# A change to a kernel

A Trainium2 kernel in raw Bass. Each change is traced through the code before it is run; then its result is given, and at the end why.

## The inputs

From the reference program:

~~~python
D_MODEL = 1024
BATCH = 1
SEQ = 1024
DEPTH = 2
GRID_W = 64
CTX_LEN = 256
HEAD_DIM = 64
CONV_W = 256
CONV_GROUPS = 4
CONV_K = 3
RET_HEADS = 6
RET_W = RET_HEADS * HEAD_DIM
NA_HEADS = 6
NA_W = NA_HEADS * HEAD_DIM
MIX_W = CONV_W + RET_W + NA_W
RET_CHUNK = 128
WIN_H = 8
WIN_W = 16
ROPE_BASE = 10000.0
LN_EPS = 1e-5
DEEPNORM_ALPHA = (2 * DEPTH) ** 0.25
DEEPNORM_BETA = (8 * DEPTH) ** -0.25
PROJ_SPLITS = (RET_W, RET_W, NA_W, NA_W,
               RET_W, RET_W, NA_W, NA_W,
               CONV_W, CONV_W, CONV_W, CONV_W)
PROJ_W = sum(PROJ_SPLITS)
KV_W = 2 * RET_W + 2 * NA_W
F32 = jnp.float32
DEPTH_2 = 1
POOL_WINDOWS = (2, 4, 8, 16)
POOL_GROUPS = len(POOL_WINDOWS)
POOL_WIDTH = D_MODEL // 2
POOL_GROUP_DIM = POOL_WIDTH // POOL_GROUPS
RNN_WIDTH = D_MODEL
RNN_HEADS = 16
RNN_HEAD_DIM = RNN_WIDTH // RNN_HEADS
RNN_CONV = 4
LRU_C = 8.0
D_FF = 3 * D_MODEL
FFN_CONV = 3
PLE_DIM = 256
N_BRANCH = 2
RMS_EPS = 1e-6
IN_POOL = POOL_WIDTH
IN_RNN_X = RNN_WIDTH
def setup_inputs(seed=0):
    out = dict(first_inputs(seed))
    for name, value in second_inputs(seed + 1).items():
        if name != "x":
            out[name + "_2"] = value
    return out
def setup_inputs(seed=0):
    import zlib
    import numpy as np
    out = dict(_drawn_inputs(seed))
    spreads = {}
    factors = {'ctx': 3.256,
     'b_mod': 8.0,
     'conv_b': 51.425,
     'na_rpb': 64.0,
     'ln_g': 3.363,
     'b_rg_gates_2': 46.684,
     'ffn_conv_b_2': 5.164,
     'g_ple_gate_2': 22.815,
     'g_ple_post_2': 11.574,
     'ln_b': 7.24,
     'g_mix_pre_2': 3.297,
     'g_mix_post_2': 3.754,
     'pool_scale_2': 4.236,
     'conv_b_2': 2.668,
     'g_ffn_pre_2': 2.691,
     'g_ffn_post_2': 3.88}
    for name, (base, spread) in spreads.items():
        noise = np.random.default_rng([zlib.crc32(name.encode()), seed]).standard_normal(out[name].shape)
        drawn = base * np.exp(spread * noise) if base else spread * noise
        out[name] = __import__('jax').numpy.asarray(drawn.astype(out[name].dtype))
    for name, factor in factors.items():
        out[name] = (out[name] * factor).astype(out[name].dtype)
    return out
~~~

## The kernel

This version passes the check below. Parts that the changes do not touch are left out, as marked.

~~~python
from contextlib import ExitStack
import numpy as np
import concourse.bass as bass
from concourse import mybir
F32 = mybir.dt.float32
F32R = mybir.dt.float32r
ALU = mybir.AluOpType
ACT = mybir.ActivationFunctionType
AX = mybir.AxisListType
P = 128
D = 1024
KD = D // P
SEQ = 1024
CTX = 256
T1 = CTX + SEQ
NT = T1 // P
NC = CTX // P
HD = 64
PAIRS = 3
# ... lines 20 to 28 stand in the diff
MASKED = -1e30
FF_GROUPS, FF_CHUNKS = 3, 8
L_SLABS = 40
G_RET, G_NA, G_CONV, G_OUT = 0, 12, 24, 32
G_RNN = 2 * L_SLABS
G_RMIX = G_RNN + 16
G_POOL = G_RMIX + 16
G_PMIX = G_POOL + 4
# ... lines 37 to 52 left out
VEC = {}
# ... lines 54 to 66 left out
    TEMPS[_name] = _at
    _at += 8
OUT_TILES = [[(0, 2), (2, 4), (6, 4)], [(2, 2), (4, 3), (7, 3)]]
BACK = [1, 0] + list(range(NT - 1, NC, -1))
# ... lines 71 to 76 stand in the diff
    def count(self):
        return self.n if self.j is None else self.j * self.per + (self.n + self.m)
    def step(self, ins):
        ins.then_inc(self.sem, 1)
        if self.j is None:
            self.n += 1
        else:
            self.m += 1
    def link(self, ins):
        self.step(ins)
        self.eng.wait_ge(self.sem, self.count())
    def enter(self, j, per):
        self.j, self.per, self.m = j, per, 0
    def leave(self, turns):
        assert self.m == self.per, (self.m, self.per)
        self.n += turns * self.per
        self.j = None
def build_kernel(nc, xT, cT, modw, vecs, mats, ropes, rets, bias, s8, s4, s2, rgw, poolw, pooltab, pT, outT):
    V, A, T, G = nc.vector, nc.scalar, nc.tensor, nc.gpsimd
    with ExitStack() as ctx:
        arena = ctx.enter_context(nc.sbuf_tensor("arena", [P, 53208], F32))
        base = 229344 - 53208 * 4
        def at(name, word, shape, dt=F32):
            size = int(np.prod(shape[1:]))
            assert word + size <= 53208, name
            return nc.alloc_sbuf_tensor_at(name, shape, dt, offset=base + 4 * word)
        W_A, W_B, W_C = 0, 2 * KD * T1, 3 * KD * T1
# ... lines 104 to 108 left out
        Y = at("Y", W_B, [P, KD, T1])
        QK = at("QK", W_C, [P, 6, T1])
        Vt = at("Vt", W_C + 6 * T1, [P, NT, 3 * P])
        W_CT = W_C + 6 * T1 + NT * 3 * P
# ... lines 113 to 121 left out
        dtmp = at("dtmp", W_CT + 2304, [P, 6, P])
        qw = [at("qw0", W_CT + 2304, [P, 2, 4 * P]), at("qw1", W_B + 1024, [P, 2, 4 * P])]
        kw = at("kw", W_B, [P, 2, NT, P])
        W_YNA = W_B + 5 * T1
        VT = at("VT", W_YNA, [P, 3, T1])
# ... lines 127 to 137 stand in the diff
        xin = at("xin", W_C, [P, KD, T1])
        stage = at("stage", W_C + 8 * T1, [P, 3, T1])
        y_sum = stage[:, 2, :]
# ... lines 141 to 173 left out
        st = at("st", w + 232, [P, 2, 8])
# ... lines 175 to 177 left out
        ident, ones, blk = cm[:, 0, :], cm[:, 1, :], cm[:, 2, :]
        def vcol(name, i, n=1):
            o, size = VEC[name]
            assert i + n <= size
            return vec[:, o + i:o + i + n]
        ps = ctx.enter_context(nc.psum_tensor("ps", [P, 8 * 512], F32))
        BANK = 512
        x_saved = nc.dram_tensor("x_saved", [KD, P, T1], F32).ap()
        sems = {}
        def sem(name):
            sems[name] = ctx.enter_context(nc.semaphore(name))
            return sems[name]
        raw_loaded = [sem("raw_loaded0"), sem("raw_loaded1")]
        zero_set = sem("zero_set")
        hi_done, split_done = sem("hi_done"), sem("split_done")
        slab_done, evac_done = sem("slab_done"), sem("evac_done")
        const_in, x_in, mod_in = sem("const_in"), [sem(f"x_in{i}") for i in range(4)], [sem(f"mod_in{i}") for i in range(8)]
        modring_in = [sem("modring_in0"), sem("modring_in1")]
        cact_ready, mod_used = sem("cact_ready"), sem("mod_used")
        sp_tmp, sp_hi, sp_lo = sem("sp_tmp"), sem("sp_hi"), sem("sp_lo")
        dve_step, act_step = sem("dve_step"), sem("act_step")
        tab_in, rot_ready, rope_done = sem("tab_in"), sem("rot_ready"), sem("rope_done")
        vt_ready, vt_used = sem("vt_ready"), sem("vt_used")
        kt_ready, kt_used = sem("kt_ready"), sem("kt_used")
        lg_ready, dtab, wtab = sem("lg_ready"), sem("dtab"), sem("wtab")
        u_ready, state_ready = sem("u_ready"), sem("state_ready")
        qw_ready = sem("qw_ready")
        sc_ready, sd_ready, o_ready, o_used = sem("sc_ready"), sem("sd_ready"), sem("o_ready"), sem("o_used")
# ... lines 206 to 216 stand in the diff
                                                               sem("std_ready"))
        diff_ready, xn_ready = sem("diff_ready"), sem("xn_ready")
        sq_added, y_added = sem("sq_added"), sem("y_added")
        rnn_xc, rnn_gates, rnn_act, rnn_m2, rnn_mult = (sem("rnn_xc"), sem("rnn_gates"), sem("rnn_act"),
                                                                  sem("rnn_m2"), sem("rnn_mult"))
        mix_used, pool_d, pool_ps = sem("mix_used"), sem("pool_d"), sem("pool_ps")
        ff_conv, ff_gelu, acc_used, out_ready, out_done = (sem("ff_conv"), sem("ff_gelu"),
# ... lines 224 to 234 stand in the diff
                sp.dma_start(raw[s][:, :k * P], array[bass.ds(place, 1)].rearrange("a p n -> p (a n)"))\
                    .then_inc(raw_loaded[s], 16)
            for i in range(0, 8, 2):
                sp.dma_start(modfirst[:, 2 * i:2 * i + 2, :], modw[2 * i:2 * i + 2].rearrange("a p n -> p a n"))\
                    .then_inc(mod_in[i], 16)
            load(0, 0, s8, 0, KD)
            load(1, 1, s8, 1, KD)
# ... lines 242 to 248 stand in the diff
                        sp.wait_ge(split_done, j * 2 + (g0 + s - 1))
                        load(None, s, array, j * step + place, k)
            for n in range(KD):
                sp.wait_ge(out_ready, n + 1)
                sp.dma_start(outT[n], B2[:, n, :]).then_inc(out_done, 16)
            sp.wait_ge(out_done, 16 * KD)
        @block.gpsimd
        def _(pool):
# ... lines 257 to 259 left out
            def split(s, k, g):
                n = k * P
                G.tensor_tensor(w_hi[s][:, :n], raw[s][:, :n], zero.to_broadcast([P, n]), ALU.add).then_inc(hi_done, 1)
# ... lines 263 to 265 left out
            def weighted_queries(l):
                pool.wait_ge(wtab, l + 1)
                for p in range(PAIRS):
                    q = o_groups(l, p)
                    for i, (n0, cnt) in enumerate(OUT_TILES[l]):
                        if i == 1:
                            pool.wait_ge(u_ready, 2 * (3 * l + p) + 2)
                        elif q + i:
                            pool.wait_ge(o_ready, q + (1 if i else 0))
                        qs = QK[:, 3 + p, n0 * P:(n0 + cnt) * P].rearrange("p (t f) -> p t f", f=P)
                        for d in range(2):
# ... lines 277 to 283 stand in the diff
                        split(s, KD, s)
                lo = 1 if g0 == 0 else 0
                with pool.Fori(lo, pairs) as j:
                    for s, k in ((0, k0), (1, k1)):
                        g = j * 2 + (g0 + s)
                        pool.wait_ge(raw_loaded[s], j * 16 + (8 * g0 + 16))
                        pool.wait_ge(slab_done, g - 1)
# ... lines 291 to 293 left out
        FULL = [(0, 0, 512), (512, 512, 512), (1024, 1024, 256)]
        XONLY = [(CTX, 0, 512), (CTX + 512, 512, 512)]
        XPART = [(CTX, CTX, 512 - CTX), (512, 512, 512), (1024, 1024, 256)]
# ... lines 297 to 301 left out
        def _(pe):
            def slab(g, s, hi, lo, k_n, segs, slot, ready=None, first=False, between=None):
# ... lines 304 to 307 left out
                for k in range(k_n):
                    if ready is not None:
                        pe.wait_ge(sp_lo, ready + k + 1)
                    kk = slice(k * P, (k + 1) * P)
                    for wt, xx, n in ((w_hi, hi, 0), (w_hi, lo, 1), (w_lo, hi, 2)):
                        for t0, c0, size in segs:
                            last = T.matmul(ps[:, o + c0:o + c0 + size], wt[s][:, kk], xx[:, k, t0:t0 + size],
# ... lines 315 to 339 left out
            for l in range(2):
# ... lines 341 to 425 left out
                for p in range(PAIRS):
# ... lines 427 to 430 left out
                    for d in range(2):
                        for x, n in enumerate(BACK if d else range(NT - 1)):
                            b = 3 * d * BANK + x * P
                            last = T.matmul(ps[:, b:b + P], kw[:, d, n, :], Vt[:, n, p * P:(p + 1) * P],
# ... lines 435 to 462 left out
                slab(g0 + G_NA + 6, 0, h_hi, h_lo, KD, part, 3)
                pe.wait_ge(evac_done, g0 + G_NA + 6)
                transpose_values(18 * l + 9)
                slab(g0 + G_NA + 7, 1, h_hi, h_lo, KD, part, 3)
                with pe.Fori(1, 3) as j:
# ... lines 468 to 538 stand in the diff
                            if k == 1:
                                pe.wait_ge(evac_done, j * 2 + (g0 + G_CONV + s))
                            if k in (1, 3, 5):
# ... lines 542 to 547 left out
                pe.wait_ge(evac_done, g0 + L_SLABS)
                pe.wait_ge(y_added, l + 1)
                for t0, c0, size in segs:
                    last = T.matmul(ps[:, c0:c0 + size], ones, y_sum[:, t0:t0 + size], start=True, stop=True)
                last.then_inc(stat_ready, 1)
                for k in range(KD):
                    pe.wait_ge(stat_sq, 8 * l + k + 1)
                    for t0, c0, size in segs:
                        last = T.matmul(ps[:, 3 * BANK + c0:3 * BANK + c0 + size], ones, stage[:, k % 2, t0:t0 + size],
# ... lines 557 to 559 left out
            def sumsq(base_k):
                for k in range(KD):
                    sq = T2[:, k % 2, :] if base_k == 16 else C2[:, 8 + k, :]
                    pe.wait_ge(stat_sq, {16: 16, 25: 32, 34: 48}[base_k] + k + 1)
                    for t0, c0, size in SEC:
                        last = T.matmul(ps[:, 4 * BANK + c0:4 * BANK + c0 + size], ones, sq[:, t0:t0 + size],
                                        start=(k == 0), stop=(k == KD - 1))
                    last.then_inc(stat_used, 1)
            def sumsq_added(m, total):
                pe.wait_ge(sq_added, m)
                for t0, c0, size in SEC:
                    last = T.matmul(ps[:, 4 * BANK + c0:4 * BANK + c0 + size], ones, total[:, t0:t0 + size],
# ... lines 572 to 622 left out
        def _(act):
# ... lines 624 to 648 left out
            for l in range(2):
# ... lines 650 to 657 left out
                def evac_part(g, dst, func=ACT.Copy, scale=1.0):
                    evac(g, dst[:, skip:], T1 - skip, 3, func, scale, skip)
# ... lines 660 to 695 left out
                A.activation(gch[:], lgl[:, 12:18], ACT.Exp, scale=float(P)).then_inc(wtab, 1)
                evac_values(18 * l)
                for p in range(PAIRS):
                    for i, (n0, cnt) in enumerate(OUT_TILES[l]):
                        act.wait_ge(o_ready, o_groups(l, p) + i + 1)
                        b = (i % 2) * BANK
# ... lines 702 to 712 stand in the diff
                        if HN_AT[l][u] == 8:
                            taken(0, QK)
                        act.wait_ge(hn_diff, c + 1)
                        A.activation(hn_tmp[:, 0, c0:c0 + size],
                                     QK[:, bass.ds(j + 3, 1), c0:c0 + size].rearrange("p a n -> p (a n)"), ACT.Square)\
                            .then_inc(hn_sq, 1)
                        if HN_AT[l][u] == 6:
                            taken(0, QK)
                        act.wait_ge(hn_var, c + 1)
# ... lines 722 to 800 stand in the diff
                            act.wait_ge(mod_used, MOD_FIRST + 8 + m - 5)
                        act.dma_start(modring6[:, m % 6, :], modw[MOD_FIRST + 8 + m]).then_inc(mod_in[m % 6], 16)
                for m in range(6):
# ... lines 804 to 813 left out
                cs = xcols(l)
# ... lines 815 to 836 left out
                if l == 0:
                    for k in range(KD):
                        act.wait_ge(sp_tmp, TEMPS["h1"] + k + 1)
                        A.activation(h_hi[:, k, :], xin[:, k, :], ACT.Copy).then_inc(sp_hi, 1)
                        own.link(A.activation(Y[:, k, :], Y[:, k, :], ACT.Identity, scale=vcol("lng0", k),
                                              bias=vcol("lnb0", k)))
# ... lines 843 to 968 left out
        def _(dve):
# ... lines 970 to 1021 left out
            for l in range(2):
# ... lines 1023 to 1041 left out
                V.tensor_scalar(wk[:, 0:6], lgl[:, 0:6], vcol("cols", 0), None, ALU.mult)
                V.tensor_scalar(wk[:, 6:12], lgl[:, 6:12], vcol("cols", 1), None, ALU.mult).then_inc(dtab, 1)
# ... lines 1044 to 1048 left out
                for p in range(PAIRS):
# ... lines 1050 to 1063 left out
                    def decayed(i):
# ... lines 1065 to 1068 left out
                        for a in range(2):
                            b = (6 + a) * BANK
                            last = V.tensor_tensor(SD[i % 2][:, a, :cnt * P].rearrange("p (t f) -> p t f", f=P),
# ... lines 1072 to 1075 left out
                    for d in range(2):
                        dve.wait_ge(u_ready, 2 * (3 * l + p) + d + 1)
                        for x in range(NT - 1):
                            for a in range(2):
# ... lines 1080 to 1083 left out
                                else:
                                    ins = V.scalar_tensor_tensor(ST[r, d, x, r], ST[r, d, x - 1, r],
# ... lines 1086 to 1096 left out
                with dve.Fori(0, PAIRS) as j:
                    own.enter(j, 2 * nu)
                    for u, (c0, size) in enumerate(HN_SEGS[l]):
                        c = j * nu + (9 * l + u)
                        o = QK[:, bass.ds(j + 3, 1), c0:c0 + size].rearrange("p a n -> p (a n)")
                        y = Y[:, bass.ds(j + 2, 1), c0:c0 + size].rearrange("p a n -> p (a n)")
                        dve.wait_ge(hn_mean, c + 1)
                        V.tensor_tensor(o, o, ps[:, 6 * BANK:6 * BANK + size], ALU.subtract).then_inc(hn_diff, 1)
                        dve.wait_ge(hn_std, c + 1)
                        own.link(V.reciprocal(hn_tmp[:, 1, c0:c0 + size], hn_tmp[:, 1, c0:c0 + size]))
# ... lines 1107 to 1170 stand in the diff
                    dve.wait_ge(evac_done, ge + 2)
                    if c == 0:
                        if l == 0:
# ... lines 1174 to 1202 left out
                for n in range(KD):
# ... lines 1204 to 1206 left out
                    if n:
                        dve.wait_ge(xn_ready, 8 * l + n + 1)
                        ins = V.tensor_tensor(y_sum[:, cs], Y[:, 0, cs] if n == 1 else y_sum[:, cs], Y[:, n, cs], ALU.add)
# ... lines 1210 to 1372 left out
def constants():
    f = np.float32
    ident = np.eye(P, dtype=f)
# ... lines 1376 to 1392 left out
    row, col = (t // GRID_W).astype(f), (t % GRID_W).astype(f)
# ... lines 1394 to 1396 left out
    for g in range(4):
        tab[g] = 1.0 / np.minimum(np.arange(16) + 1, 2 << g)
    pooltab = np.tile(tab.reshape(1, 64), (P, 1))
    cols = np.stack([P - 1 - i, i], 1).astype(f)
    eps = np.tile(np.array([[LN_EPS, RMS_EPS]], f), (P, 1))
# ... lines 1402 to 1423 stand in the diff
    a = {k: np.asarray(v) for k, v in inputs.items()}
    mats, rets, ropes, pooltab, cols, eps = constants()
    xall = np.concatenate([a["ctx"][0], a["x"][0]], 0)
    xT = xall.T.reshape(KD, P, T1)
# ... lines 1428 to 1453 left out
    parts = []
# ... lines 1455 to 1470 left out
    s8 = np.concatenate(parts)
# ... lines 1472 to 1484 left out
    for name, v in arrays.items():
        v = np.ascontiguousarray(v)
        ins[name] = v
        args.append(nc.dram_tensor(name, v.shape, F32, kind="ExternalInput").ap())
    args.append(nc.dram_tensor("outT", (KD, P, SEQ), F32, kind="ExternalOutput").ap())
# ... lines 1490 to 1493 left out
~~~

## The check

Each version is built for the chip and then run in the instruction-level simulator with its race detector on. The run must end, and the outputs must be finite and agree with the reference within bounds. A version can fail by a data race, a semaphore race, a deadlock, NaN or inf, wrong values, a read of memory that it has not written, or a refusal by the build. The simulator fills memory that was never written with NaN and refuses most reads of bytes that still belong to an earlier tile.

## Change 1, to the kernel above

~~~diff
--- before.py
+++ after.py
@@ -20,9 +20,9 @@
 GRID_W, WIN_H, WIN_W = 64, 8, 16
 ROWS = SEQ // GRID_W
 QT = SEQ // P
-KEYT = 5
-LOC = KEYT * P
+LOC = 3 * P
 KEYS = LOC + CTX
+BLK_W = P // ROWS
 ALPHA = 4.0 ** 0.25
 LN_EPS, RMS_EPS = 1e-5, 1e-6
 LRU_C = 8.0
@@ -71,6 +71,17 @@
 STATE_AT = [lambda n: n - 1, lambda n: 0 if n == 0 else NT - n]
 def o_groups(layer, pair):
     return 3 * (3 * layer + pair)
+def key_blocks(t, a):
+    if t >= QT:
+        return [(x, LOC + x * P if a == 0 else x * P) for x in range(NC)]
+    tiles = [NC + b for b in range(max(t - 1, 0), min(t + 2, QT))]
+    if a == 0:
+        return ([(n, LOC - (len(tiles) - x) * P) for x, n in enumerate(tiles)]
+                + [(x, LOC + x * P) for x in range(NC)])
+    return [(x, x * P) for x in range(NC)] + [(n, CTX + x * P) for x, n in enumerate(tiles)]
+def key_span(t, a):
+    cols = [c for _, c in key_blocks(t, a)]
+    return min(cols), max(cols) + P
 class Chain:
     def __init__(self, eng, sem):
         self.eng, self.sem, self.n, self.j, self.per, self.m = eng, sem, 0, None, 0, 0
@@ -127,11 +138,10 @@
         ST = at("ST", W_YNA, [P, 2, NT, P])
         SD = [at("SD0", W_YNA + 2 * T1, [P, 2, 4 * P]), at("SD1", W_B, [P, 2, 4 * P])]
         hn_tmp = at("hn_tmp", W_B, [P, 2, T1])
-        biasb = at("biasb", W_CT, [P, 2, 2, LOC])
-        Sb = [at("Sb0", W_CT + 4 * LOC, [P, KEYS]), at("Sb1", W_B + KEYS, [P, KEYS])]
-        PT = at("PT", W_B, [P, KEYS])
-        QZ = at("QZ", W_B + 2 * KEYS, [P, 2, 2, P])
-        OS = at("OS", W_B + 2 * KEYS + 512, [P, 2, P])
+        B_SLOT = 2 * LOC + CTX
+        biasb = at("biasb", W_CT, [P, 2, B_SLOT])
+        PT = at("PT", W_CT + 2 * B_SLOT, [P, 2, KEYS])
+        Sb = at("Sb", W_B, [P, 2, 2, KEYS])
         ev = at("ev", W_C, [P, 4, T1])
         convu = at("convu", W_C + 4 * T1, [P, T1 + 4])
         convo = at("convo", W_C + 5 * T1 + 8, [P, T1 + 2])
@@ -206,11 +216,10 @@
         hn_mean, hn_diff, hn_sq, hn_var, hn_std, hn_done = (sem("hn_mean"), sem("hn_diff"), sem("hn_sq"),
                                                             sem("hn_var"), sem("hn_std"), sem("hn_done"))
         bias_in = [sem("bias_in0"), sem("bias_in1")]
-        qz_ready, s_ready, nm_ready = sem("qz_ready"), sem("s_ready"), sem("nm_ready")
+        s_ready, nm_ready = sem("s_ready"), sem("nm_ready")
         p_ready, pt_ready, pt_dve, pt_act = sem("p_ready"), sem("pt_ready"), sem("pt_dve"), sem("pt_act")
-        rinv_ready, pv_ready, os_ready, ot_ready, ot_used = (sem("rinv_ready"), sem("pv_ready"), sem("os_ready"),
-                                                             sem("ot_ready"), sem("ot_used"))
-        qz_clear = sem("qz_clear")
+        rinv_ready, pv_ready, y_used = sem("rinv_ready"), sem("pv_ready"), sem("y_used")
+        ctx_clear = sem("ctx_clear")
         conv_done = sem("conv_done")
         xr_in, xs_out = sem("xr_in"), sem("xs_out")
         stat_sq, stat_used, stat_ready, std_ready = (sem("stat_sq"), sem("stat_used"), sem("stat_ready"),
@@ -224,11 +233,24 @@
                                                                     sem("acc_used"), sem("out_ready"), sem("out_done"))
         block = ctx.enter_context(nc.Block())
         CUTS = (0, 14, L_SLABS + 14, G_PMIX)
-        RUNS = [(g, (CUTS[i + 1] - g) // 2, (s8, g, 2), (s8, g + 1, 2), KD, KD) for i, g in enumerate(CUTS[:3])] + [
+        BIAS_CUTS = (0, G_CONV + 4, L_SLABS + G_CONV + 4, G_PMIX)
+        def runs(cuts):
+            return [(g, (cuts[i + 1] - g) // 2, (s8, g, 2), (s8, g + 1, 2), KD, KD) for i, g in enumerate(cuts[:3])] + [
                 (G_PMIX, 8, (s8, S8_GP, 1), (s4, 0, 1), KD, 4),
                 (G_WO, 40, (s8, S8_WO, 2), (s8, S8_WO + 1, 2), KD, KD),
                 (G_PLEP, 4, (s2, 0, 2), (s2, 1, 2), 2, 2),
                 (G_PLEG, 4, (s8, S8_PLEG, 2), (s8, S8_PLEG + 1, 2), KD, KD)]
+        def na_tiles(l):
+            return QT + (NC if l == 0 else 0)
+        def na_unit(l, j, t):
+            return (0 if l == 0 else PAIRS * na_tiles(0)) + j * na_tiles(l) + t
+        def bias_number(l, j, t):
+            return (PAIRS * l + j) * QT + t
+        def load_bias(eng, l, j, t):
+            b = bias_number(l, j, t)
+            eng.dma_start(biasb[:, b % 2, :], bias[b]).then_inc(bias_in[b % 2], 16)
+        def by_blocks(x):
+            return x.rearrange("p (b r c) -> p r b c", r=ROWS, c=BLK_W)
         @block.sync
         def _(sp):
             def load(g, s, array, place, k):
@@ -242,7 +264,19 @@
             for i in range(0, 4, 2):
                 sp.dma_start(Y[:, 2 * i:2 * i + 2, :], xT[2 * i:2 * i + 2].rearrange("k p t -> p k t"))\
                     .then_inc(x_in[i], 16)
-            for g0, pairs, a0, a1, k0, k1 in RUNS:
+            def biases(l):
+                for j in range(PAIRS):
+                    for t in range(QT):
+                        if j == 0 and t < 2:
+                            continue
+                        before = na_unit(l, j, t - 2) if t >= 2 else na_unit(l, j, 0) - (2 - t if l else 1)
+                        if t == 0 and l == 0:
+                            before = na_unit(l, j - 1, QT - 2)
+                        sp.wait_ge(nm_ready, 2 * before + 2)
+                        load_bias(sp, l, j, t)
+            for g0, pairs, a0, a1, k0, k1 in runs(BIAS_CUTS):
+                if g0 in BIAS_CUTS[1:3]:
+                    biases(BIAS_CUTS.index(g0) - 1)
                 lo = 1 if g0 == 0 else 0
                 with sp.Fori(lo, pairs) as j:
                     for s, (array, place, step), k in ((0, a0, k0), (1, a1, k1)):
@@ -277,7 +311,7 @@
                             last = G.tensor_tensor(qw[i % 2][:, d, :cnt * P].rearrange("p (t f) -> p t f", f=P), qs,
                                                    WQ[:, d, p, :].unsqueeze(1).to_broadcast([P, cnt, P]), ALU.mult)
                         last.then_inc(qw_ready, 1)
-            for g0, pairs, a0, a1, k0, k1 in RUNS:
+            for g0, pairs, a0, a1, k0, k1 in runs(CUTS):
                 if g0 == 0:
                     for s in range(2):
                         pool.wait_ge(raw_loaded[s], 16)
@@ -468,71 +502,69 @@
                     for s in range(2):
                         slab(j * 2 + (g0 + G_NA + 6 + s), s, h_hi, h_lo, KD, part, 3)
                 pe.wait_ge(evac_done, g0 + G_NA + 12)
-                tiles = QT + (NC if l == 0 else 0)
-                per = 2 * tiles
-                ub = 0 if l == 0 else 3 * 2 * (QT + NC)
-                with pe.Fori(0, PAIRS) as j:
-                    def scores(i):
-                        u = j * per + (ub + i)
-                        s, (t, a) = i % 2, divmod(i, 2)
-                        pe.wait_ge(qz_ready, u + 1)
-                        if i >= 2:
-                            pe.wait_ge(p_ready, u - 1)
-                        rows = QZ[:, t % 2, a, :]
-                        o = 2 * s * BANK
-                        if t < QT:
-                            k0 = CTX + min(max(t - 2, 0), QT - KEYT) * P
-                            T.matmul(ps[:, o:o + 512], rows, QK[:, bass.ds(j, 1), k0:k0 + 512], start=True, stop=True)
-                            T.matmul(ps[:, o + 512:o + LOC], rows, QK[:, bass.ds(j, 1), k0 + 512:k0 + LOC],
-                                     start=True, stop=True)
-                        T.matmul(ps[:, o + LOC:o + KEYS], rows, QK[:, bass.ds(j, 1), 0:CTX], start=True, stop=True)\
-                            .then_inc(s_ready, 1)
-                    def turn_keys(i):
-                        u = j * per + (ub + i)
-                        s, (t, a) = i % 2, divmod(i, 2)
-                        first = 0 if t < QT else KEYT
-                        pe.wait_ge(p_ready, u + 1)
-                        lu = j * (2 * QT) + (6 * QT * l + min(i, 2 * QT))
-                        if i:
-                            pe.wait_ge(pt_dve, lu)
-                            pe.wait_ge(pt_act, u)
-                        for x in range(first, KEYT + NC):
-                            last = T.transpose(ps[:, 4 * BANK + x * P:4 * BANK + (x + 1) * P], Sb[s][:, x * P:(x + 1) * P],
-                                               ident)
+                units = [(j, t) for j in range(PAIRS) for t in range(na_tiles(l))]
+                ub = na_unit(l, 0, 0)
+                def scores(i):
+                    j, t = units[i]
+                    if i:
+                        pe.wait_ge(nm_ready, 2 * (ub + i))
+                    q0 = CTX + t * P if t < QT else (t - QT) * P
+                    parts = []
+                    for a in range(2):
+                        o, mine = 2 * a * BANK, []
+                        for n, c in key_blocks(t, a):
+                            if mine and mine[-1][0] + mine[-1][2] == n * P and c % 512 and (c < 512) == (mine[-1][1] < 512):
+                                mine[-1][2] += P
+                            else:
+                                mine.append([n * P, c, P])
+                        parts.append([(a, o + c, k0, size) for k0, c, size in mine])
+                    for x in range(max(len(m) for m in parts)):
+                        for mine in parts:
+                            if x < len(mine):
+                                a, c, k0, size = mine[x]
+                                r = slice(HD * a, HD * (a + 1))
+                                last = T.matmul(ps[:, c:c + size], QK[r, 3 + j, q0:q0 + P], QK[r, j, k0:k0 + size],
+                                                start=True, stop=True)
+                    last.then_inc(s_ready, 1)
+                def turn_keys(i):
+                    j, t = units[i]
+                    for a in range(2):
+                        pe.wait_ge(p_ready, 2 * (ub + i) + a + 1)
+                        if ub + i:
+                            pe.wait_ge((pt_act, pt_dve)[a], ub + i)
+                        for _, c in key_blocks(t, a):
+                            o = 4 * BANK + a * KEYS + c
+                            last = T.transpose(ps[:, o:o + P], Sb[:, i % 2, a, c:c + P], ident)
                         last.then_inc(pt_ready, 1)
-                    def apply(i):
-                        u = j * per + (ub + i)
-                        t, a = divmod(i, 2)
-                        first = 0 if t < QT else KEYT
-                        if t < QT:
-                            pe.wait_ge(pt_dve, j * (2 * QT) + (6 * QT * l + i + 1))
-                        pe.wait_ge(pt_act, u + 1)
-                        if i:
-                            pe.wait_ge(os_ready, u)
-                        k0 = NC + min(max(t - 2, 0), QT - KEYT)
-                        for x in range(first, KEYT + NC):
-                            n = k0 + x if x < KEYT else x - KEYT
-                            last = T.matmul(ps[:, 6 * BANK:6 * BANK + HD], PT[:, x * P:(x + 1) * P],
-                                            Vt[:, n, bass.ds(j * P + HD * a, HD)], start=(x == first),
-                                            stop=(x == KEYT + NC - 1))
-                        last.then_inc(pv_ready, 1)
-                    def turn(t):
-                        n = j * tiles + (ub // 2 + t)
-                        pe.wait_ge(os_ready, j * per + (ub + 2 * t + 2))
-                        if t:
-                            pe.wait_ge(ot_used, n)
-                        T.transpose(ps[:, 7 * BANK:7 * BANK + P], OS[:, t % 2, :], ident).then_inc(ot_ready, 1)
-                    scores(0)
-                    scores(1)
-                    for i in range(per):
-                        turn_keys(i)
-                        if i + 2 < per:
-                            scores(i + 2)
-                        if i >= 3 and i % 2:
-                            turn(i // 2 - 1)
-                        apply(i)
-                    turn(tiles - 1)
-                pe.wait_ge(ot_used, ub // 2 + PAIRS * tiles)
+                def apply(i):
+                    j, t = units[i]
+                    pe.wait_ge(pt_act, ub + i + 1)
+                    pe.wait_ge(pt_dve, ub + i + 1)
+                    if ub + i >= 2:
+                        pe.wait_ge(y_used, ub + i - 1)
+                    o = 7 * BANK + 2 * P * (i % 2)
+                    blocks = [key_blocks(t, a) for a in range(2)]
+                    for x in range(len(blocks[0])):
+                        for a in range(2):
+                            n, c = blocks[a][x]
+                            T.matmul(ps[HD * a:HD * (a + 1), o:o + P], Vt[:, n, j * P + HD * a:j * P + HD * (a + 1)],
+                                     PT[:, a, c:c + P], start=(x == 0), stop=(x == len(blocks[0]) - 1),
+                                     skip_group_check=True)
+                    pe.wait_ge(rinv_ready, ub + i + 1)
+                    for a in range(2):
+                        last = T.matmul(ps[HD * a:HD * (a + 1), o + P:o + 2 * P],
+                                        st[:, i % 2, 6 + a:7 + a].to_broadcast([P, HD]), ident, start=True, stop=True,
+                                        skip_group_check=True)
+                    last.then_inc(pv_ready, 1)
+                scores(0)
+                for i in range(len(units)):
+                    if i + 1 < len(units):
+                        scores(i + 1)
+                    turn_keys(i)
+                    if i:
+                        apply(i - 1)
+                apply(len(units) - 1)
+                pe.wait_ge(y_used, ub + len(units))
                 with pe.Fori(0, 4) as j:
                     for s in range(2):
                         def three(k):
@@ -702,11 +734,13 @@
                         A.activation(QK[:, 3 + p, n0 * P:(n0 + cnt) * P], ps[:, b:b + cnt * P], ACT.Copy).then_inc(o_used, 1)
                 ga = g0 + G_NA
                 nu = len(HN_SEGS[l])
-                with act.Fori(0, PAIRS) as j:
+                for j in range(PAIRS):
                     def taken(s, dst):
                         act.wait_ge(slab_done, j * 2 + (ga + s + 1))
                         o = s * 3 * BANK
-                        A.activation(dst[:, bass.ds(j, 1), :].rearrange("p a n -> p (a n)"), ps[:, o:o + T1], ACT.Copy)\
+                        A.activation(dst[:, j, :CTX], ps[:, o:o + CTX], ACT.Copy)
+                        A.activation(by_blocks(dst[:, j, CTX:]),
+                                     ps[:, o + CTX:o + T1].rearrange("p (r b c) -> p r b c", r=ROWS, c=BLK_W), ACT.Copy)\
                             .then_inc(evac_done, 1)
                     for u, (c0, size) in enumerate(HN_SEGS[l]):
                         c = j * nu + (9 * l + u)
@@ -722,79 +756,43 @@
                         A.activation(hn_tmp[:, 1, c0:c0 + size], ps[:, 7 * BANK:7 * BANK + size], ACT.Sqrt,
                                      bias=vcol("eps", 0)).then_inc(hn_std, 1)
                     taken(1, VT)
-                def load_bias(j, t):
-                    act.dma_start(biasb[:, t % 2, :, :],
-                                  bias[bass.ds(j * QT + (PAIRS * QT * l + t), 1)].rearrange("u p a n -> p (u a) n"))\
-                        .then_inc(bias_in[t % 2], 16)
                 act.wait_ge(hn_done, (9, 15)[l])
-                load_bias(0, 0)
-                load_bias(0, 1)
+                load_bias(act, l, 0, 0)
+                load_bias(act, l, 0, 1)
                 for c in range(3):
-                    evac_part(ga + 6 + 2 * c, QK[:, 3 + c, :], scale=HD ** -0.5)
+                    act.wait_ge(slab_done, ga + 6 + 2 * c + 1)
+                    if l == 0:
+                        A.activation(QK[:, 3 + c, :CTX], ps[:, 0:CTX], ACT.Copy, scale=HD ** -0.5)
+                    A.activation(by_blocks(QK[:, 3 + c, CTX:]),
+                                 ps[:, CTX:T1].rearrange("p (r b c) -> p r b c", r=ROWS, c=BLK_W), ACT.Copy,
+                                 scale=HD ** -0.5).then_inc(evac_done, 1)
                     if c == 0:
                         evac_values(18 * l + 9)
                     evac_part(ga + 7 + 2 * c, Y[:, 5 + c, :], ACT.Silu)
-                tiles = QT + (NC if l == 0 else 0)
-                per = 2 * tiles
-                ub = 0 if l == 0 else 3 * 2 * (QT + NC)
-                act.wait_ge(qz_clear, l + 1)
-                def query(j, i):
-                    u = j * per + (ub + i)
-                    t, a = divmod(i, 2)
-                    c0 = CTX + t * P if t < QT else (t - QT) * P
-                    if not isinstance(j, int) or PAIRS * per * l + j * per + i >= 4:
-                        act.wait_ge(s_ready, u - 3)
-                    r = slice(HD * a, HD * (a + 1))
-                    A.activation(QZ[r, t % 2, a, :], QK[r, bass.ds(j + 3, 1), c0:c0 + P], ACT.Copy)\
-                        .then_inc(qz_ready, 1)
-                def pair(j, more):
-                    def exps(i):
-                        u = j * per + (ub + i)
-                        s, t = i % 2, i // 2
-                        act.wait_ge(nm_ready, u + 1)
-                        o = 2 * s * BANK
-                        if t < QT:
-                            A.activation(Sb[s][:, :LOC], Sb[s][:, :LOC], ACT.Exp, bias=st[:, s, 2:3],
-                                         accum_out=st[:, s, 3:4])
-                        A.activation(Sb[s][:, LOC:], ps[:, o + LOC:o + KEYS], ACT.Exp, bias=st[:, s, 2:3],
-                                     accum_out=st[:, s, 4:5]).then_inc(p_ready, 1)
-                    def rest(i):
-                        u = j * per + (ub + i)
-                        c0 = 512 if i < 2 * QT else LOC
-                        act.wait_ge(pt_ready, u + 1)
-                        A.activation(PT[:, c0:KEYS], ps[:, 4 * BANK + c0:4 * BANK + KEYS], ACT.Copy).then_inc(pt_act, 1)
-                    def output(i):
-                        u = j * per + (ub + i)
-                        s, (t, a) = i % 2, divmod(i, 2)
-                        act.wait_ge(rinv_ready, u + 1)
-                        act.wait_ge(pv_ready, u + 1)
-                        if t >= 2:
-                            act.wait_ge(ot_ready, j * tiles + (ub // 2 + t - 1))
-                        A.activation(OS[:, t % 2, HD * a:HD * (a + 1)], ps[:, 6 * BANK:6 * BANK + HD], ACT.Copy,
-                                     scale=st[:, s, 6:7]).then_inc(os_ready, 1)
-                    exps(0)
-                    act.wait_ge(nm_ready, j * per + (ub + 2))
-                    load_bias(j, 2)
-                    for i in range(per):
-                        rest(i)
-                        if i + 4 < per:
-                            query(j, i + 4)
-                        elif more:
-                            query(j + 1, i + 4 - per)
-                        if i + 1 < per:
-                            exps(i + 1)
-                        output(i)
-                        if i % 2 and i // 2 + 3 < QT:
-                            act.wait_ge(nm_ready, j * per + (ub + i + 3))
-                            load_bias(j, i // 2 + 3)
-                        if more and i == 2 * QT - 2:
-                            load_bias(j + 1, 0)
-                            load_bias(j + 1, 1)
-                for i in range(4):
-                    query(0, i)
-                with act.Fori(0, PAIRS - 1) as j:
-                    pair(j, True)
-                pair(PAIRS - 1, False)
+                units = [(j, t) for j in range(PAIRS) for t in range(na_tiles(l))]
+                ub = na_unit(l, 0, 0)
+                def exps(i, a):
+                    j, t = units[i]
+                    c0, c1 = key_span(t, a)
+                    act.wait_ge(nm_ready, 2 * (ub + i) + a + 1)
+                    p = Sb[:, i % 2, a, c0:c1]
+                    A.activation(p, p, ACT.Exp, bias=st[:, i % 2, 2 + a:3 + a], accum_out=st[:, i % 2, 4 + a:5 + a])\
+                        .then_inc(p_ready, 1)
+                def turned(i):
+                    c0, c1 = key_span(units[i][1], 0)
+                    act.wait_ge(pt_ready, 2 * (ub + i) + 1)
+                    if ub + i:
+                        act.wait_ge(pv_ready, ub + i)
+                    A.activation(PT[:, 0, c0:c1], ps[:, 4 * BANK + c0:4 * BANK + c1], ACT.Copy).then_inc(pt_act, 1)
+                exps(0, 0)
+                exps(0, 1)
+                for i in range(len(units)):
+                    if i + 1 < len(units):
+                        exps(i + 1, 0)
+                    turned(i)
+                    if i + 1 < len(units):
+                        exps(i + 1, 1)
+                act.wait_ge(y_used, ub + len(units))
                 def load_second(m):
                     if l == 0 and m < 24:
                         if m >= 6:
@@ -1107,64 +1105,51 @@
                         own.link(V.tensor_tensor(o, o, hn_tmp[:, 1, c0:c0 + size], ALU.mult))
                         V.tensor_tensor(y, y, o, ALU.mult).then_inc(hn_done, 1)
                 own.leave(PAIRS)
-                V.memset(QZ[:], 0.0).then_inc(qz_clear, 1)
-                tiles = QT + (NC if l == 0 else 0)
-                per = 2 * tiles
-                ub = 0 if l == 0 else 3 * 2 * (QT + NC)
-                locals_ = 2 * QT
-                steps_per = locals_ * 3 + (per - locals_)
-                with dve.Fori(0, PAIRS) as j:
-                    own.enter(j, steps_per)
-                    def maxima(i):
-                        u = j * per + (ub + i)
-                        s, (t, a) = i % 2, divmod(i, 2)
-                        o = 2 * s * BANK
-                        dve.wait_ge(s_ready, u + 1)
-                        if i >= 2:
-                            dve.wait_ge(p_ready, u - 1)
-                        if t < QT:
-                            dve.wait_ge(bias_in[t % 2], j * (16 * QT // 2) + (16 * (3 * QT // 2 * l + t // 2 + 1)))
-                        if i >= 2:
-                            dve.wait_ge(pt_ready, u - 1)
-                        if t < QT:
-                            own.step(V.reduce_max(st[:, s, 0:1], ps[:, o + LOC:o + KEYS], AX.X))
-                            own.link(V.tensor_tensor_reduce(out=Sb[s][:, :LOC], in0=ps[:, o:o + LOC],
-                                                            in1=biasb[:, t % 2, a, :], scale=1.0, scalar=MASKED,
-                                                            op0=ALU.add, op1=ALU.max, accum_out=st[:, s, 1:2]))
-                            V.tensor_scalar(st[:, s, 2:3], st[:, s, 0:1], st[:, s, 1:2], -1.0, ALU.max, ALU.mult)\
-                                .then_inc(nm_ready, 1)
-                        else:
-                            own.link(V.reduce_max(st[:, s, 0:1], ps[:, o + LOC:o + KEYS], AX.X))
-                            V.tensor_scalar(st[:, s, 2:3], st[:, s, 0:1], -1.0, None, ALU.mult).then_inc(nm_ready, 1)
-                    def sums(i):
-                        u = j * per + (ub + i)
-                        s, t = i % 2, i // 2
-                        dve.wait_ge(p_ready, u + 1)
-                        if i >= 2:
-                            dve.wait_ge(os_ready, u - 1)
-                        if t < QT:
-                            own.link(V.tensor_tensor(st[:, s, 5:6], st[:, s, 3:4], st[:, s, 4:5], ALU.add))
-                            V.reciprocal(st[:, s, 6:7], st[:, s, 5:6]).then_inc(rinv_ready, 1)
-                            dve.wait_ge(pt_ready, u + 1)
-                            V.tensor_copy(PT[:, 0:512], ps[:, 4 * BANK:5 * BANK]).then_inc(pt_dve, 1)
-                        else:
-                            V.reciprocal(st[:, s, 6:7], st[:, s, 4:5]).then_inc(rinv_ready, 1)
-                    def place(t):
-                        c0 = CTX + t * P if t < QT else (t - QT) * P
-                        dve.wait_ge(ot_ready, j * tiles + (ub // 2 + t + 1))
-                        y = Y[:, bass.ds(j + 5, 1), c0:c0 + P].rearrange("p a n -> p (a n)")
-                        V.tensor_tensor(y, ps[:, 7 * BANK:7 * BANK + P], y, ALU.mult).then_inc(ot_used, 1)
-                    maxima(0)
-                    maxima(1)
-                    for i in range(per):
-                        sums(i)
-                        if i >= 4 and i % 2 == 0:
-                            place(i // 2 - 2)
-                        if i + 2 < per:
-                            maxima(i + 2)
-                    place(tiles - 2)
-                    place(tiles - 1)
-                own.leave(PAIRS)
+                units = [(j, t) for j in range(PAIRS) for t in range(na_tiles(l))]
+                ub = na_unit(l, 0, 0)
+                def maxima(i):
+                    j, t = units[i]
+                    dve.wait_ge(s_ready, ub + i + 1)
+                    b = bias_number(l, j, min(t, QT - 1))
+                    dve.wait_ge(bias_in[b % 2], 16 * (b // 2 + 1))
+                    m = st[:, i % 2, :]
+                    for a in range(2):
+                        c0, c1 = key_span(t, a)
+                        o = 2 * a * BANK
+                        own.link(V.tensor_tensor_reduce(out=Sb[:, i % 2, a, c0:c1], in0=ps[:, o + c0:o + c1],
+                                                        in1=biasb[:, b % 2, a * LOC + c0:a * LOC + c1], scale=1.0,
+                                                        scalar=MASKED, op0=ALU.add, op1=ALU.max, accum_out=m[:, a:a + 1]))
+                        V.tensor_scalar(m[:, 2 + a:3 + a], m[:, a:a + 1], -1.0, None, ALU.mult).then_inc(nm_ready, 1)
+                def sums(i):
+                    dve.wait_ge(p_ready, 2 * (ub + i) + 2)
+                    V.reciprocal(st[:, i % 2, 6:8], st[:, i % 2, 4:6]).then_inc(rinv_ready, 1)
+                def turned(i):
+                    c0, c1 = key_span(units[i][1], 1)
+                    dve.wait_ge(pt_ready, 2 * (ub + i) + 2)
+                    if ub + i:
+                        dve.wait_ge(pv_ready, ub + i)
+                    V.tensor_copy(PT[:, 1, c0:c1], ps[:, 4 * BANK + KEYS + c0:4 * BANK + KEYS + c1]).then_inc(pt_dve, 1)
+                def place(i):
+                    j, t = units[i]
+                    dve.wait_ge(pv_ready, ub + i + 1)
+                    o = 7 * BANK + 2 * P * (i % 2)
+                    if t < QT:
+                        y = Y[:, 5 + j, CTX:].rearrange("p (r b c) -> p r b c", r=ROWS, c=BLK_W)[:, :, t, :]
+                        outs = [ps[:, o + x * P:o + (x + 1) * P].rearrange("p (r c) -> p r c", c=BLK_W) for x in range(2)]
+                    else:
+                        y = Y[:, 5 + j, (t - QT) * P:(t - QT + 1) * P]
+                        outs = [ps[:, o + x * P:o + (x + 1) * P] for x in range(2)]
+                    own.link(V.tensor_tensor(y, outs[0], y, ALU.mult))
+                    V.tensor_tensor(y, outs[1], y, ALU.mult).then_inc(y_used, 1)
+                maxima(0)
+                for i in range(len(units)):
+                    if i + 1 < len(units):
+                        maxima(i + 1)
+                    sums(i)
+                    turned(i)
+                    if i:
+                        place(i - 1)
+                place(len(units) - 1)
                 cs = xcols(l)
                 for c in range(2):
                     ge = g0 + G_CONV + 4 * c
@@ -1402,22 +1387,25 @@
     return mats, rets, ropes, pooltab, cols, eps
 def bias_layout(rpb):
     L, H = rpb.shape[:2]
-    q = np.arange(P)
-    kk = np.arange(LOC)
-    out = np.empty((L, PAIRS, QT, P, 2, LOC), np.float32)
+    i = np.arange(P)
+    out = np.zeros((L, PAIRS, QT, P, 2 * LOC + CTX), np.float32)
     for t in range(QT):
-        k0 = min(max(t - 2, 0), QT - KEYT)
-        r, c = 2 * t + q // GRID_W, q % GRID_W
-        kr, kc = 2 * k0 + kk // GRID_W, kk % GRID_W
+        r, c = i // BLK_W, BLK_W * t + i % BLK_W
         rs = np.clip(r - WIN_H // 2, 0, ROWS - WIN_H)
         cs = np.clip(c - WIN_W // 2, 0, GRID_W - WIN_W)
-        ok = ((kr[None] >= rs[:, None]) & (kr[None] < rs[:, None] + WIN_H)
-              & (kc[None] >= cs[:, None]) & (kc[None] < cs[:, None] + WIN_W))
-        dr = np.where(ok, kr[None] - r[:, None] + WIN_H - 1, 0)
-        dc = np.where(ok, kc[None] - c[:, None] + WIN_W - 1, 0)
-        part = np.where(ok[None, None], rpb[:, :, dr, dc], np.float32(MASKED))
-        out[:, :, t] = part.reshape(L, PAIRS, 2, P, LOC).transpose(0, 1, 3, 2, 4)
-    return out.reshape(L * PAIRS * QT, P, 2, LOC)
+        for a in range(2):
+            for n, col in key_blocks(t, a):
+                if n < NC:
+                    continue
+                kr, kc = i // BLK_W, BLK_W * (n - NC) + i % BLK_W
+                ok = ((kr[None] >= rs[:, None]) & (kr[None] < rs[:, None] + WIN_H)
+                      & (kc[None] >= cs[:, None]) & (kc[None] < cs[:, None] + WIN_W))
+                dr = np.where(ok, kr[None] - r[:, None] + WIN_H - 1, 0)
+                dc = np.where(ok, kc[None] - c[:, None] + WIN_W - 1, 0)
+                part = np.where(ok[None, None], rpb[:, a::2][:, :, dr, dc], np.float32(MASKED))
+                at = a * LOC + col
+                out[:, :, t, :, at:at + P] = part
+    return out.reshape(L * PAIRS * QT, P, 2 * LOC + CTX)
 def kernel(**inputs):
     import concourse.bacc as _bacc
     from concourse.bass_utils import run_bass_kernel_spmd as _run
~~~

### Trace

1. Hunks in order.
- Constants: `LOC` 640→384, `KEYS` 896→640, `BLK_W` = 128//16 = 8.
- New `key_blocks` and `key_span`.
- Buffers: `biasb` [P,2,1024], `PT` [P,2,640], `Sb` [P,2,2,640]; `QZ` and `OS` are gone.
- Semaphores: `qz_*`, `os_ready` and `ot_*` go; `y_used` and `ctx_clear` come.
- Sync queue: slab runs cut at 28 and 68, with `biases(l)` between them. GpSimd keeps `CUTS`.
- TensorE: attention unrolled over units (j,t). Scores in banks 0-3, transposes from 4*BANK over 1280 columns, output in bank 7.
- ScalarE: blocked evacuation, `exps`, `turned`. VectorE: `maxima`, `sums`, `turned`, `place`.
- Host: new `bias_layout`.

2. Space. `biasb` takes W_CT..+2048 and `PT` +2048..+3328. The old pair ended at 2560+896 = 3456. `Sb` is 2560 words at W_B, exactly Y rows 0 and 1; the old `OS` also ended at 2*896+512+256 = 2560. The retention output sits in Y rows 2-4 and the gates in rows 5-7, so neither is touched. `hn_tmp` shares W_B. Its readers finish before `hn_done`, and VectorE's first `Sb` write waits for `s_ready`. It closes.

3. Could the sync queue block slabs that attention needs? Load g waits for `split_done` ≥ g-1. Load 27 needs slab 25 split, and that split waits for `slab_done` ≥ 24. Slabs 0..23 include the last attention projection (12+11 = 23), so load 27 is issued without attention. Load 28 would need slab 26 split, hence `slab_done` ≥ 25, a convolution slab after attention. The cut at 28 is therefore the last safe point. Layer 1 repeats this at 68. Run lengths are 14, 20 and 24 pairs, and 28+40+48 = 116 = G_PMIX. `raw_loaded` waits count by g and do not depend on cuts.

4. Bias slots and counts. Slot b%2 equals t%2, because QT = 8.
- Layer 0, j=0, t=2: waits for `nm_ready` ≥ 2, both maxima of unit 0.
- Layer 0, j=1, t=0: before = unit (0,6), so ≥ 14; slot 0 was last read there.
- Layer 0, j=1, t=1: before = 10-1 = 9, so ≥ 20. Context units 8 and 9 use `min(t, QT - 1)`, slot 1, so this is the right last reader.
- Layer 1, j=1: t=0 uses 38-2 = 36 (tile 6) and t=1 uses 37 (tile 7).
VectorE waits for 16*(b//2+1): b=0 → 16; b=24 → 208, the 13th load of slot 0. A slot's next load follows a `nm_ready` that VectorE raised after waiting for the previous load, so two DMAs never share one count in flight. ScalarE issues only t=0,1 of j=0, after `hn_done`.

5. Layout. For a=0 the bias columns are local 0..383 and context 384..639. For a=1, a*LOC puts context at 384..639 and local at 640..1023. Context units read 384..639 for both heads, which is zeros. Query block t spans columns 8t..8t+7. The window runs from 8t-8 to 8t+14, inside blocks t-1..t+1. At t=0 it is 0..15 and at t=7 it is 48..63, inside the two blocks kept. `rpb[:, a::2]` picks heads a, a+2, a+4, matching 2j+a. Values correct.

6. Permutation. `by_blocks` writes (b r c) from PSUM (r b c), 8*16*8 = 1024. K, V and Q use the same order; the gates stay in natural order and `place` views Y as (r b c) at block t. Shapes are [P,16,8] on both sides. In `taken` only the second activation increments. The Trainium skill's TensorE page states that the ScalarE queue is strict FIFO, and the context half precedes on that queue. The passing `wk` pair signals in the same form on VectorE.

7. Scores, t=3, a=0: matmuls to 0..383, 384..511 and 512..639. For a=1, context 0..255, local 256..511, then 512..639, all plus 1024. No write crosses a bank. At t=0 or 1, a=1, context merges with local because keys 0..511 are contiguous. Row tiles 0 and 64 write banks 0-1 and 2-3 only, so the row-tile rule holds. `scores(i)` waits for 2*(ub+i), both maxima of i-1, the only readers of banks 0-3.

8. Accumulation. Heads interleave their groups in bank 7 with outputs on partitions 0-63 and 64-127. The Trainium skill's PSUM page clears written-bits per bank and quadrant, so a start of one head leaves the other's bits. The reciprocal matmuls start only after both groups end, and a cleared bit does not alter data. The stationary broadcast times `ident` gives 1/sum for query q on 64 rows; `place` multiplies both terms.

9. Reuse, general i.
- `Sb[(i+1)%2]`: VectorE's `turned(i-1)` waited for `pt_ready` 2(ub+i), so both transposes of i-1 are done.
- `PT`: both `turned(i)` wait for `pv_ready` ≥ ub+i, `apply(i-1)` done.
- `st` 6:8: `sums(i)` follows `turned(i-1)`, which waited for `apply(i-2)`.
- `st` 4:6: `exps(i+1)` follows `nm_ready` of i+1, issued after `sums(i-1)`, with a linked instruction between.
- Bank 7 half i%2: `y_used` ≥ ub+i-1, `place(i-2)` done.
- Transpose columns: `pt_act` and `pt_dve` ≥ ub+i, waived only at unit 0, where `evac_done` precedes.

10. Deadlock? PE iteration i: scores(i+1), turn_keys(i), apply(i-1). VectorE: maxima(i+1), sums(i), turned(i), place(i-1). ScalarE: exps(i+1,0), turned(i), exps(i+1,1). `scores(i+1)` needs maxima(i), one iteration back. `turn_keys(i)` needs exps(i,1) and turned(i-1). `turned(i)` needs apply(i-1), which needs sums(i-1), turned(i-1) and place(i-3). All are earlier or same-iteration in consistent order. Last: apply(29) and place(29), then `y_used` 30. Layer 1 starts at ub = 30 and ends at 54. No cycle.

11. Bank sharing. Head 0's transposes reach column 2687 and head 1's start at 2688, both inside bank 5. ScalarE's copy of head 0 may run while TensorE writes head 1's tiles, or while VectorE reads them. In bank 7, `place(i-1)` may read one half while `apply(i)` writes the other. The PSUM page calls concurrent same-bank, same-quadrant access a hardware collision. No printed wait separates these in time. Bytes are disjoint, so no data dependency is broken; whether the check's simulator reports a bank overlap without a byte overlap is not shown. This is the one open risk.

12. After attention, ScalarE and TensorE wait for the whole `y_used` before convolution; VectorE has run every `place`. `ctx_clear` is never waited on in printed lines. Each operand keeps one PSUM input per VectorE instruction.

13. Weighing: values, byte ordering, counts and progress all close. The riskiest new access is ScalarE's read of `ps[:, 4*BANK+c0:...]` into bank 5 beside head 1's transposes. Its bytes are closed by `pt_ready` and `pt_act`; its bank is not. The forecast is a pass, with a bank conflict as the main alternative.

Verdict before the run: it passes the check (chance of passing: 66 in 100).

### Result

The version failed with a data race.

~~~text
PsumBankConflict: PSUM bank conflict (core 0): Activation READ(ps) and the earlier PE WRITE(ps) both use PSUM bank 5, partitions 0-31, and nothing orders them: the earlier instruction is PE instruction #2284 and engine Activation is only synchronized with PE instructions through #2281.
Prior Instruction I-2359 :  PE Matmult out=[dt.float32@ps_set+2944:[[4096, 128], [1, 128]]] in=[dt.float32@cm_106_set:[[384, 128], [1, 128]], dt.float32@Sb_74_set+896:[[2560, 128], [1, 128]]] start_tensor_calc=True stop_tensor_calc=True is_transpose=True tile_size=(128, 128) tile_position=(0, 0) 
Current Instruction I-11322 : ACT Activation wait:S[pt_ready]>=1 out=[dt.float32@PT_73_set+128:[[1280, 128], [1, 512]]] in=[dt.float32@ps_set+2176:[[4096, 128], [1, 512]], 0, 1, 0] func=ActivationFunctionType.Copy  update:S[pt_act]++1
~~~

## Trying a fix

Step 11 found this: I-11322 reads ps+2176..2687, into bank 5, while I-2359 (PE #2284) writes head 1's tile at ps+2944; `pt_ready` ≥ 1 reaches only #2281. Each bank needs one ordered reader; splitting at 512 supplies it. Step 11's bank 7 overlap needs `place(i-1)` before `apply(i)`.

~~~diff
--- before.py
+++ after.py
@@ -531,6 +531,7 @@
                     for a in range(2):
                         pe.wait_ge(p_ready, 2 * (ub + i) + a + 1)
-                        if ub + i:
-                            pe.wait_ge((pt_act, pt_dve)[a], ub + i)
+                        if a == 0 and ub + i:
+                            pe.wait_ge(pt_act, ub + i)
+                            pe.wait_ge(pt_dve, ub + i)
                         for _, c in key_blocks(t, a):
                             o = 4 * BANK + a * KEYS + c
@@ -541,6 +542,6 @@
                     pe.wait_ge(pt_act, ub + i + 1)
                     pe.wait_ge(pt_dve, ub + i + 1)
-                    if ub + i >= 2:
-                        pe.wait_ge(y_used, ub + i - 1)
+                    if ub + i:
+                        pe.wait_ge(y_used, ub + i)
                     o = 7 * BANK + 2 * P * (i % 2)
                     blocks = [key_blocks(t, a) for a in range(2)]
@@ -784,5 +785,5 @@
                     if ub + i:
                         act.wait_ge(pv_ready, ub + i)
-                    A.activation(PT[:, 0, c0:c1], ps[:, 4 * BANK + c0:4 * BANK + c1], ACT.Copy).then_inc(pt_act, 1)
+                    A.activation(PT[:, 0, c0:BANK], ps[:, 4 * BANK + c0:5 * BANK], ACT.Copy).then_inc(pt_act, 1)
                 exps(0, 0)
                 exps(0, 1)
@@ -1129,5 +1130,6 @@
                     if ub + i:
                         dve.wait_ge(pv_ready, ub + i)
-                    V.tensor_copy(PT[:, 1, c0:c1], ps[:, 4 * BANK + KEYS + c0:4 * BANK + KEYS + c1]).then_inc(pt_dve, 1)
+                    V.tensor_copy(PT[:].rearrange("p a n -> p (a n)")[:, BANK:KEYS + c1],
+                                  ps[:, 5 * BANK:4 * BANK + KEYS + c1]).then_inc(pt_dve, 1)
                 def place(i):
                     j, t = units[i]
~~~

ScalarE now reads bank 4 only and VectorE banks 5 and 6, after both heads' transposes. Head 0 ends at 640 and head 1 starts there, so the flat copy meets no unwritten column. `turn_keys(i)` needs `turned(i-1)` and `apply(i)` needs `place(i-1)`, both issued without needing either, so no cycle appears. Counts of every semaphore stay the same. The remaining risk is a second fault in left-out lines or in the unrolled blocks after the first unit. Chance of passing: 77 in 100.

The patched version passed the check.

The run confirms that no bank conflict, deadlock or wrong value remains in the simulator; the patched version was not run on a chip. The patch cures the fault. Head 0's transposes now all wait for `pt_dve`, though only columns 512..639 reach bank 5, and `apply(i)` can no longer overlap `place(i-1)`. The `y_used` hunk and the `pt_dve` wait were not tested alone. Two sentences written before that run go too far. A bank may have two readers on different engines, as long as waits order their accesses. And `place(i-1)` does need `turn_keys(i)`, because VectorE issues it behind `turned(i)`; there is still no cycle, because `place(i-1)` does not need `apply(i)`, and TensorE issues `turn_keys(i)` before `apply(i)`.

## Why change 1 failed

The Trainium skill's PSUM page gives the deciding rule: guard by bank × quadrant, not by address. Before the change, VectorE copied only bank 4 and ScalarE only bank 5, and `turn_keys(i)` waited for `pt_dve` and `pt_act` before it rewrote either; output had bank 6. The same rule governs bank 7. On a chip the harm comes when accesses overlap in time: that page measures a `PSUM_COLLISION` even at disjoint columns, and colliding readers mostly get wrong data.

The trace in hindsight. Step 11 found the place and turned it aside: "Bytes are disjoint, so no data dependency is broken; whether the check's simulator reports a bank overlap without a byte overlap is not shown." The text of the check does not name bank conflicts, but step 11 itself had cited the collision rule, which goes by bank and quadrant and not by bytes, and said "No printed wait separates these in time". Step 13 then ranked that certain lack of order below a pass.

Step 9 closed "Transpose columns" and "Bank 7 half" by bytes alone. In bank 7, `y_used` ≥ ub+i-1 covers only `place(i-2)`, so `apply(i)` could write beside `place(i-1)`. That second fault was real by the same rule, though no run reported it; the patched version waits for `y_used` ≥ ub+i. The transpose columns hid a third: head 0's transposes of unit i write 2560..2687 after waiting for `pt_act` alone, so they could run beside VectorE's copy of head 1 of unit i-1 out of bank 5. The patched version waits for `pt_dve` too before head 0. The counts in steps 2 to 4 hold on recount.

To carry over. When a change packs PSUM regions at a stride that is not a whole bank (here `KEYS` = 640 columns), or splits one bank into alternating halves, list each engine's accesses by bank and quadrant and require that waits, directly or through a chain of them, order any two engines' accesses there, even where the columns are disjoint.
